# A change to a kernel

A Trainium2 kernel in raw Bass. Each change is traced through the code before it is run; then its result is given, and at the end why.

## The inputs

From the reference program:

~~~python
D_MODEL = 1024
BATCH = 1
SEQ = 256
DEPTH = 2
GRID_W = 64
CTX_LEN = 256
HEAD_DIM = 64
ATTN_SCALE = HEAD_DIM ** -0.5
BLOCK = 128
N_MIX_HEADS = D_MODEL // HEAD_DIM
A_HEADS = N_MIX_HEADS // 2
A_KV_HEADS = A_HEADS // 4
A_WINDOW = 128
B_HEADS = N_MIX_HEADS - A_HEADS
NA_KH_MAX = 8
NA_KW = 16
NA_QCOLS = 16
NA_KCOLS = 32
C_HEADS = D_MODEL // (2 * HEAD_DIM)
C_VDIM = 2 * HEAD_DIM
ROPE_THETA = 10000.0
ROPE_AXIS_DIM = HEAD_DIM // 2
FF_DIM = 256 * math.ceil(8 * D_MODEL / (3 * 256))
N_EXPERTS = 8
TOP_K = 2
EXPERT_FF = 7 * D_MODEL // 2
LN_EPS = 1e-5
N_EVEN = (DEPTH + 1) // 2
N_ODD = DEPTH // 2
DN_ALPHA = (2 * DEPTH) ** 0.25
DN_BETA = (8 * DEPTH) ** -0.25
MASK_VALUE = -1e30
A_Q = A_HEADS * HEAD_DIM
A_KV = A_KV_HEADS * HEAD_DIM
B_W = B_HEADS * HEAD_DIM
AB_SPLITS = [A_Q, A_Q + A_KV, A_Q + 2 * A_KV, A_Q + 2 * A_KV + B_W, A_Q + 2 * A_KV + 2 * B_W]
AB_IN = A_Q + 2 * A_KV + 3 * B_W
AB_OUT = A_Q + B_W
C_QK = C_HEADS * 2 * HEAD_DIM
~~~

The reference program's inputs, by name, type and shape:

~~~text
x: float32 [1, 256, 1024]
c: float32 [1, 1024]
ctx: float32 [1, 256, 1024]
c_ctx: float32 [1024]
w_mod: float32 [2, 1024, 6144]
b_mod: float32 [2, 6144]
ln_g: float32 [2, 2, 1024]
ln_b: float32 [2, 2, 1024]
w_in_ab: float32 [1, 1024, 2304]
w_out_ab: float32 [1, 1024, 1024]
sink_a: float32 [1, 8]
rpb_b: float32 [1, 8, 15, 31]
w_in_c: float32 [1, 1024, 3072]
w_out_c: float32 [1, 1024, 1024]
lam_c: float32 [1, 4, 64]
subln_c: float32 [1, 128]
w_ffn_up: float32 [1, 1024, 5632]
w_ffn_down: float32 [1, 2816, 1024]
w_router: float32 [1, 1024, 8]
w_exp_up: float32 [1, 8, 1024, 7168]
w_exp_down: float32 [1, 8, 3584, 1024]
~~~

## The kernel

This version passes the check below. Parts that the changes do not touch are left out, as marked.

~~~python
import math
from contextlib import ExitStack
import numpy as np
import concourse.bass as bass
from concourse import mybir
F32 = mybir.dt.float32
F32R = mybir.dt.float32r
U32 = mybir.dt.uint32
I32 = mybir.dt.int32
ALU = mybir.AluOpType
ACT = mybir.ActivationFunctionType
AX = mybir.AxisListType
P = 128
D = 1024
KT = D // P
SEQ = 256
CTX = 256
BLK = 4
TOK = BLK * P
DEPTH = 2
# ... lines 21 to 30 left out
FF = 2816
FT = FF // P
DU = 1 + (FT - 2) // 4
# ... lines 34 to 37 left out
ALPHA = (2 * DEPTH) ** 0.25
SCALE = HD ** -0.5
MASK = -1e30 / SCALE
LAM_INIT = 0.8 - 0.6 * math.exp(-0.3)
# ... lines 42 to 48 stand in the diff
DR = 2 * ROWS - 1
DC = 2 * NKW - 1
ZL = 2 * GRID_W - 1
C_ID, C_ROT, C_MA, C_MB, C_COS, C_SIN, C_IOTA, C_ADD = 0, 128, 256, 768, 832, 1088, 1344, 1352
C_ALL = 1354
NS = 3
BIG = 2 * P
SLOTS = BIG + NS * LANE
# ... lines 57 to 116 left out
def trunk(nc, x, ctx_in, vecs, consts, item_consts, w_mod, ln_g, ln_b, w_in_ab, w_out_ab, sink_a, rpb, w_in_c,
          w_out_c, lam_c, subln, w_up, w_down, w_router, w_eup, w_edown, out):
    ctx = ExitStack()
    with ctx:
        base = 16512
        def sb(name, shape, dt, off):
            return nc.alloc_sbuf_tensor_at(name, shape, dt, offset=base + off)
        def sem(name):
            return ctx.enter_context(nc.semaphore(name))
        K = 1024
# ... lines 127 to 133 stand in the diff
        CN = sb("CN", [P, C_ALL], F32, 112 * K)
        o = 112 * K + 5440
        assert 4 * C_ALL <= 5440
        ZERO = sb("ZERO", [P, 512], F32, o); o += 2048
        VT = sb("VT", [P, 160], F32, o); o += 640
        ST = sb("ST", [P, KT, LANE], F32, o); o += 1024
        MODC = sb("MODC", [P, DEPTH, 48, 2], F32, o); o += 768
# ... lines 141 to 143 left out
        SM = sb("SM", [P, 384], F32, o); o += 1536
        IDX = sb("IDX", [P, 2, 8], U32, o); o += 64
        R0 = 125 * K
        assert o <= R0, o
        F = sb("F", [P, KT, TOK], F32, R0)
        ROWS_PRE = sb("ROWS_PRE", [P, 2, 512], F32, R0 + 58 * K)
# ... lines 150 to 156 left out
        S = sb("S", [P, 2, 4, 512], F32, R0 + 58 * K)
        PT = sb("PT", [P, 2, 512], F32, R0 + 74 * K)
        PT0 = sb("PT0", [P, 4, 512], F32, R0 + 74 * K)
        OSB = sb("OSB", [P, D], F32, R0 + 78 * K)
        OSBX = sb("OSBX", [P, D], F32, R0 + 52 * K)
# ... lines 162 to 167 stand in the diff
        T = sb("T", [P, 2, 512], F32, R0 + 60 * K)
        GATE = sb("GATE", [P, 2, D], F32, R0 + 64 * K)
        LNR = sb("LNR", [P, 2, D], F32, R0 + 72 * K)
        TMP = sb("TMP", [P, 512], F32, R0 + 80 * K)
# ... lines 172 to 204 left out
        GS = sb("GS", [P, NS, EFT, LANE], F32, R0 + 40 * K)
# ... lines 206 to 211 left out
        CM = sb("CM", [P, CM_ALL], F32, R0 + 60 * K)
# ... lines 213 to 250 left out
        MODF = SM[:, 352:368].rearrange("p (g k) -> p g k", g=2)
        GW = SM[:, 224:240].rearrange("p (b e) -> p b e", b=2)
        PS = ctx.enter_context(nc.psum_tensor("PS", [P, 8, 512], F32))
# ... lines 254 to 262 stand in the diff
        def move_chunk(w, n0, kh):
            chunks.append(("m", w[kh * 512:(kh + 1) * 512, n0:n0 + 512].rearrange("(k p) n -> p k n", p=P)))
        wi = w_in_ab[0]
        for n0 in (0, 256, 512, 768, 1024, 1280, 1536):
            stat_chunk(wi, n0)
        move_chunk(wi, 1792, 0)
        move_chunk(wi, 1792, 1)
        C_OUT0 = len(chunks)
# ... lines 271 to 273 left out
        C_UP = len(chunks)
        for st in range(FT // 2):
            stat_chunk(w_up[0], st * 256)
            stat_chunk(w_up[0], FF + st * 256)
        C_DN = len(chunks)
# ... lines 279 to 294 left out
        loads = []
        m_next = 0
        for part in (("mod", 0), ("mod", 1), ("mod", 2), ("weight", 0), ("mod", 3), ("weight", 1),
# ... lines 298 to 308 stand in the diff
        pos = {key: i for i, key in enumerate(key for key in loads if key not in early)}
        def mod_block(n):
            return (0, 2, 1, 3)[n] if n < MOD_PRE else n % NB_MOD
        def raw(kind, c):
            if (kind, c) in early:
                return RAWF[:, c, :]
            return RAW[:, pos[kind, c] % RING, :]
        def landed(kind, c):
            if (kind, c) in early:
                return s_early[c], 16
            return s_landed[pos[kind, c] % RING], 16 * (pos[kind, c] // RING + 1)
        def kview(kind, t):
            k = {"s": 8, "m": 4, "h": 2}[kind]
            return t[:, 0:CW // 2 if kind == "h" else CW].rearrange("p (k n) -> p k n", k=k)
# ... lines 323 to 332 left out
        s_modused = sem("mod_chunk_used")
        s_hi = sem("weights_hi_ready")
        s_lo = sem("weights_lo_ready")
        s_khalf = sem("first_contraction_half_used")
        s_fold = sem("norm_rows_folded")
        s_vt = sem("vectors_transposed")
# ... lines 339 to 344 stand in the diff
        s_zp = sem("bias_pad_zeroed")
        s_zpl = sem("bias_pad_landed")
# ... lines 347 to 355 left out
        s_rope = sem("rope_done")
# ... lines 357 to 379 left out
        s_yread = sem("sublayer_out_read")
# ... lines 381 to 445 left out
        s_lam = sem("lambda_exp_input")
        s_lame = sem("lambda_exp_done")
# ... lines 448 to 454 stand in the diff
        def n_keys(l, b):
            return CTX if l == 0 and b < 2 else TOK
        def pts_before(gi):
            return 4 * gi if gi <= NG0 else 4 * NG0 + 2 * (gi - NG0)
# ... lines 459 to 468 left out
        y_read = [0, 8, 16, 20]
# ... lines 470 to 507 left out
        N_ROPE0, N_ROPE = 6, 6 + 16
        def projection(l):
# ... lines 510 to 527 left out
            c0 = 0 if l == 0 else C_IN1
# ... lines 529 to 571 left out
        def _(sp):
            sp.dma_start(VR[:, :], vecs[0:112, :]).then_inc(s_const, 16)
            sp.dma_start(VRN[:, :], vecs[112:160, :]).then_inc(s_const, 16)
            sp.dma_start(CN[:, :], consts).then_inc(s_const, 16)
            for b in range(2):
                sp.dma_start(X[:, b, :], ctx_in[0, b * P:(b + 1) * P, :]).then_inc(s_x, 16)
                sp.dma_start(X[:, 2 + b, :], x[0, b * P:(b + 1) * P, :]).then_inc(s_x, 16)
            def load_mod(m):
                l, nb, kh = m // N_MOD, mod_block(m // 2), m % 2
                sp.dma_start(raw("mod", m), w_mod[l, nb, kh]).then_inc(landed("mod", m)[0], 16)
            order_of = {v: k for k, v in pos.items()}
# ... lines 583 to 589 stand in the diff
                    kind, src = chunks[c]
                    sp.dma_start(kview(kind, raw(what, c)), src).then_inc(landed(what, c)[0], 16)
            sp.wait_ge(s_lo, C_MOE)
            sp.wait_ge(s_tab, 1)
            def load_experts(i, phase):
                e = {}
                for q, (who, what, st, h) in enumerate(order):
# ... lines 597 to 601 left out
                    if q >= MRING or not isinstance(i, int):
                        sp.wait_ge(*chunk_used(q - MRING, i))
# ... lines 604 to 607 left out
                    sp.dma_start(expert_raw(q), src.rearrange("e p n -> p (e n)")).then_inc(s_mland[q % MRING], 16)
# ... lines 609 to 614 left out
            sp.wait_ge(*chunk_used(2 - MRING, last_i + 1))
            sp.dma_start(LNR3[:, 0, :], ln_g[1, 1].partition_broadcast(P)).then_inc(s_lnr3, 16)
            sp.dma_start(LNR3[:, 1, :], ln_b[1, 1].partition_broadcast(P)).then_inc(s_lnr3, 16)
            for n, (b, half) in enumerate(((2, 0), (2, 1), (3, 0), (3, 1))):
                cols = slice(half * 512, (half + 1) * 512)
                sp.wait_ge(s_fin, n + 1)
                sp.dma_start(out[0, (b - 2) * P:(b - 1) * P, cols], X[:, b, cols]).then_inc(s_out, 16)
            sp.wait_ge(s_out, 64)
        @block.gpsimd
        def _(gp):
            gp.memset(ZP[:, :], 0.0).then_inc(s_zp, 1)
            gp.memset(ZERO[:, :], 0.0).then_inc(s_zero, 1)
            gp.memset(ST[:, :, 2:LANE], 0.0).then_inc(s_stz, 1)
# ... lines 628 to 635 left out
            gp.wait_ge(s_modused, 2 * MOD_PRE)
            rows = ZP[:, 0:ZL]
            gp.dma_start(fbias, rows.unsqueeze(1).to_broadcast([B_HEADS * DR, GRID_W, ZL])).then_inc(s_fb, 16)
# ... lines 639 to 659 left out
            for b in (2, 3):
# ... lines 661 to 666 left out
                gp.tensor_tensor(xb, xb, LNR[:, 1, :], ALU.add).then_inc(s_ln, 1)
# ... lines 668 to 671 left out
        def _(pe):
            mm = nc.tensor.matmul
# ... lines 674 to 679 left out
            nc.tensor.transpose(PS[:, 7, 112:160], VRN[:, :], CN[0:48, C_ID:C_ID + 48]).then_inc(s_vt, 1)
            def mod_columns(n, bank):
                pe.wait_ge(s_modrow, n + 1)
                for j in range(4):
                    at = (mod_block(n) * 4 + j) * 2
# ... lines 685 to 690 stand in the diff
                for k in range(4):
                    last = mm(PS[k * LANE:(k + 1) * LANE, bank, :], ST[:, kh * 4 + k, :], w[:, k, :],
                              start=(kh == 0), stop=(kh == 1))
                last.then_inc(s_modused, 1)
# ... lines 695 to 720 left out
            mod_columns(1, 2).then_inc(s_modcol, 1)
            pe.wait_ge(s_lo, 1)
            first_half(0, 0, 0, range(0, 2))
            pe.wait_ge(s_modrow, 1)
# ... lines 725 to 728 left out
            pe.wait_ge(s_modrow, 2)
            mod_half(3, 0, 7)
            mod_half(3, 1, 7)
            pe.wait_ge(s_lo, 2)
            first_half(2, 1, 0, range(0, 4))
            mod_columns(2, 3)
            mod_columns(3, 3).then_inc(s_modcol, 1)
# ... lines 736 to 754 left out
            def h_halves(h):
                for half in range(2):
                    for j in range(2):
                        b = 2 * half + j
                        pe.wait_ge(s_xh, ln_before[h - 1] + b + 1)
                        if j == 0:
                            pe.wait_ge(s_yread, y_read[h - 1] + 4 + 2 * half + 2)
                        for dt in range(KT):
                            bank, at = half_place(half, dt)
# ... lines 764 to 767 left out
            def gates(p):
                l, seg = p // 2, 2 if p % 2 == 0 else 5
                for s, st in ((0, 1), (1, 0)) if l == 0 else ((1, 0),):
                    for half in range(2):
                        for j in range(4):
                            col = MODC[:, l, seg * 8 + half * 4 + j, st:st + 1].to_broadcast([P, P])
                            last = nc.tensor.transpose(PS[:, gate_bank(p, s, half), j * P:(j + 1) * P], col, ident)
                        last.then_inc(s_gps, 1)
            def split_ready(c):
                pe.wait_ge(s_lo, c + 1)
                return c % 2
            def rope(l, i, tiles):
                for n, tt, j in rope_tiles(l, i):
                    pe.wait_ge(s_qdr, tiles)
                    if n >= 2:
                        pe.wait_ge(s_rope, n - 1)
                    mm(PS[:, 6 + n % 2, 0:SEQ], CN[:, C_ROT:C_ROT + P], tt[:, j, CTX:TOK],
                       start=True, stop=True).then_inc(s_rps, 1)
            def project(l):
# ... lines 787 to 806 left out
                def plain(n0):
                    return lambda W, w, k: kview("s", W[:, w, :])[:, k, n0:n0 + P]
                every, lat = slice(0, TOK), slice(CTX, TOK)
                if l == 0:
                    plan = ["q", "q", "a", "q", "q", "k", "k"]
# ... lines 812 to 817 stand in the diff
                        for b in range(BLK):
                            def fill(ps, b=b):
                                for k in range(KT):
                                    tk = slice(b * P, (b + 1) * P)
                                    last = mm3(ps, HH[:, k, tk], HL[:, k, tk], kview("s", WH[:, w, :])[:, k, :],
# ... lines 823 to 829 left out
                    if c > c0:
                        rope(l, c - c0 - 1, drained)
                    drained = t[0]
                    c += 1
                rope(l, c - c0 - 1, drained)
                for nh in range(1 if l == 0 else 2):
# ... lines 836 to 838 left out
                    for kh in range(2):
                        w = split_ready(c)
                        for b in range(BLK):
                            for k in range(4):
                                tk = slice(b * P, (b + 1) * P)
                                last = mm3(PS[:, tile_bank(l, t[0] + b), :], HH[:, kh * 4 + k, tk], HL[:, kh * 4 + k, tk],
                                           kview("m", WH[:, w, :])[:, k, :], kview("m", WL[:, w, :])[:, k, :],
                                           kh == 0 and k == 0, kh == 1 and k == 3)
                            if kh == 1:
# ... lines 848 to 853 stand in the diff
                gs = groups[0]
                pe.wait_ge(s_qdr, NT0)
                pe.wait_ge(s_rope, N_ROPE0)
# ... lines 857 to 887 left out
                    last.then_inc(s_ops, 1)
                scores(0, *gs[0], range(4))
# ... lines 890 to 907 stand in the diff
                    weigh(i, b, g, 1)
            def attention1():
                pe.wait_ge(s_qdr, NT0 + NT1)
                pe.wait_ge(s_rope, N_ROPE)
# ... lines 912 to 930 left out
                def weigh(i):
# ... lines 932 to 934 left out
                    pe.wait_ge(s_otr, NG0)
# ... lines 936 to 942 left out
                def turn_block(q):
                    pe.wait_ge(s_ob, q + 1)
                    pe.wait_ge(s_exp, 4 * (NG0 + NG1))
# ... lines 946 to 958 left out
                        turn_block(0)
                turn_block(1)
# ... lines 961 to 967 stand in the diff
                        pe.wait_ge(s_gate, 4 if l == 0 else 10)
                    for kh in range(2):
# ... lines 970 to 981 left out
            def ffn():
                c = C_UP
                for st in range(FT // 2):
                    if st == 1:
# ... lines 986 to 994 stand in the diff
                                    if k == 0:
                                        pe.wait_ge(s_hf, h_before[1] + KT)
                                last = mm3(PS[:, st % 2 * 4 + gu * 2 + j, :],
                                           kview("s", WH[:, w, :])[:, k, j * P:(j + 1) * P],
# ... lines 999 to 1002 left out
                pe.wait_ge(s_mul, FT - 2)
                for i, (nh, u, nk, k0) in enumerate(units):
                    w = split_ready(c)
# ... lines 1006 to 1012 stand in the diff
                        for k in range(nk):
                            last = mm3(PS[:, y_bank(1, nh, b), :], down_hi(i)[:, k, tk], down_lo(i)[:, k, tk],
                                       kview(kind, WH[:, w, :])[:, k, :], kview(kind, WL[:, w, :])[:, k, :],
                                       u == 0 and k == 0, u == DU - 1 and k == nk - 1)
                        if u == DU - 1:
# ... lines 1018 to 1046 stand in the diff
                for k in (0, 4, 1, 5, 2, 6, 3, 7):
                    if k < 4:
# ... lines 1049 to 1062 left out
                tri, one = CM[:, M_TRI:M_TRI + P], CM[:, M_ONE:M_ONE + P]
# ... lines 1064 to 1072 left out
                mm(PS[:, 2, 8:16], one, MASKS[:, 0, :], start=False, stop=True).then_inc(s_rk, 1)
                pe.wait_ge(s_pr, 1)
                mm(PS[0:NC, 3, 16:24], one[0:NC, 0:NC], CMPR, start=True, stop=True).then_inc(s_nd, 1)
                pe.wait_ge(s_pp, 1)
                mm(PS[0:NC, 3, 24:25], tri[0:NC, 0:NC], PRES, start=True, stop=True).then_inc(s_ix, 1)
# ... lines 1078 to 1080 left out
                mm(PS[0:1, 3, 72:72 + n], CM[0:NC, M_E:M_E + 1], CHOICE, start=True, stop=True).then_inc(s_tb, 1)
# ... lines 1082 to 1325 left out
        def _(act):
            fn = nc.scalar.activation
            done = [0]
            def split(upto):
                for c in range(done[0], min(upto, C_MOE)):
                    act.wait_ge(*landed("weight", c))
                    if c >= 2:
                        act.wait_ge(*used[c - 2])
                    fn(WH[:, c % 2, 0:width(c)], raw("weight", c)[:, 0:width(c)], ACT.Copy).then_inc(s_hi, 1)
                    done[0] = c + 1
            act.wait_ge(s_vtc, 1)
            for s in range(2):
                fn(ST[:, :, s], VT[:, 96 + 8 * s:104 + 8 * s], ACT.Silu).then_inc(s_silu, 1)
            def mod_row_out(n, bank):
                act.wait_ge(s_modused, 2 * n + 2)
                fn(mod_row(n), PS[:, bank, :].rearrange("p (j q) -> p j q", j=4), ACT.Copy)\
                    .then_inc(s_modrow, 1)
# ... lines 1343 to 1346 left out
            def modulate_first(half):
                act.wait_ge(s_xt, KT)
                act.wait_ge(s_modc, half + 1)
# ... lines 1350 to 1361 left out
            mod_row_out(2, 6)
            mod_row_out(3, 7)
# ... lines 1364 to 1370 stand in the diff
                        if h == 3 and s == 1:
                            continue
                        last = fn(F[:, dt, lo:lo + 256], PS[:, dt % 4, lo:lo + 256], ACT.Identity,
                                  bias=MODC[:, l, seg * 8 + dt, s:s + 1],
# ... lines 1375 to 1397 left out
            def attention0():
                gs = groups[0]
# ... lines 1400 to 1419 left out
                for i, (b, g) in enumerate(gs):
                    nk = n_keys(0, b)
                    for j in range(4):
                        n = 4 * i + j
                        act.wait_ge(s_ptp, n + 1)
# ... lines 1425 to 1432 stand in the diff
                            exps(i + 1, gs[i + 1][0], j)
                    block_hi(i)
            def attention1():
                def exps(i):
                    gi = NG0 + i
                    for j in range(4):
                        act.wait_ge(s_nm, NG0 + 4 * i + j + 1)
# ... lines 1440 to 1446 left out
                def squares(i):
                    q, g = i // 4, i % 4
                    act.wait_ge(s_osb, i + 1)
                    for h in range(2):
                        at = 2 * g + h
                        fn(TQ[:, :], osb1(q)[:, at * P:(at + 1) * P], ACT.Square,
                           accum_out=SS(q)[:, at:at + 1]).then_inc(s_sqa, 1)
# ... lines 1454 to 1479 left out
            def gates(p):
                n = (0, 4, 8, 10)[p]
                for s in ((0, 1) if p < 2 else (1,)):
                    for half in range(2):
                        act.wait_ge(s_gps, n + 1)
                        dst = GATE3 if p == 3 else GATE[:, s, :]
                        fn(dst[:, half * 512:(half + 1) * 512], PS[:, gate_bank(p, s, half), :], ACT.Copy)\
                            .then_inc(s_gate, 1)
                        n += 1
            def root_table():
                fn(SM[:, 247:248], CN[:, C_IOTA:C_IOTA + 1], ACT.Sqrt)
# ... lines 1491 to 1497 stand in the diff
                    act.wait_ge(s_rs, 4 * p + b + 1)
                    fn(X[:, b, :], X[:, b, :], ACT.Identity, bias=NMR[:, b:b + 1], scale=RS[:, b:b + 1])\
                        .then_inc(s_xh, 1)
                def modulate(half, dts):
                    for dt in dts:
                        act.wait_ge(s_hps, h_before[h] + half * KT + dt // 2 * 2 + 2)
                        bank, at = half_place(half, dt)
                        fn(F[:, dt, half * CTX:(half + 1) * CTX], PS[:, bank, at:at + CTX], ACT.Identity,
                           bias=MODC[:, l, seg * 8 + dt, 1 - half:2 - half],
                           scale=MODC[:, l, (seg + 1) * 8 + dt, 1 - half:2 - half]).then_inc(s_hf, 1)
# ... lines 1508 to 1521 left out
            def mixer(l):
# ... lines 1523 to 1528 left out
                c0 = C_OUT0 if l == 0 else C_OUT1
# ... lines 1530 to 1536 left out
            def product_hi(i):
                nh, u, nk, k0 = units[i]
                if i >= 2:
                    act.wait_ge(*used[C_DN + i - 2])
                act.wait_ge(s_mul, min(k0 + nk, FT))
                fn(down_hi(i)[:, 0:nk, :], GT[:, k0:k0 + nk, :], ACT.Copy).then_inc(s_gh, 1)
            for st in range(FT // 2):
                cg = C_UP + 2 * st
                split(cg + 2)
                for j in range(2):
# ... lines 1547 to 1549 left out
                    fn(T[:, j, :], PS[:, st % 2 * 4 + j, :], ACT.Silu).then_inc(s_silg, 1)
                    if j == 0:
                        split(cg + 3)
                split(cg + 4)
                if st == 3:
# ... lines 1555 to 1570 stand in the diff
            h_router()
            act.wait_ge(s_lp, 1)
# ... lines 1573 to 1577 left out
            def gathered(i, dt):
                act.wait_ge(s_gat, i * KT + (dt + 1))
                ps = PS[:, 7 if dt % 2 == 0 else 1, 0:SLOTS]
                shift, scale = MODC[:, 1, 24 + dt, 0:1], MODC[:, 1, 32 + dt, 0:1]
                fn(FE[:, dt, :], ps[:, 0:BIG], ACT.Identity, bias=shift, scale=scale)
                fn(FS[:, dt, :], ps[:, BIG:SLOTS], ACT.Identity, bias=shift, scale=scale).then_inc(s_gev, 1)
# ... lines 1584 to 1604 left out
            for kh in range(2):
                for dt in (4 * kh, 4 * kh + 1):
                    act.wait_ge(s_gat, 4 * kh + 2)
                    fn(FE[:, dt, :], PS[:, dt // 2, dt % 2 * BIG:(dt % 2 + 1) * BIG], ACT.Identity,
                       bias=MODC[:, 1, 24 + dt, 0:1], scale=MODC[:, 1, 32 + dt, 0:1]).then_inc(s_gev, 2)
# ... lines 1610 to 1712 left out
        def _(dve):
# ... lines 1714 to 1718 left out
            def link(ins):
                ins.then_inc(chain_sem[0], 1)
                chain[0] += 1
                dve.wait_ge(chain_sem[0], term[0] + chain[0])
            def split(upto):
                for c in range(done[0], min(upto, C_MOE)):
                    dve.wait_ge(s_hi, c + 1)
                    n = width(c)
                    v.tensor_tensor(WL[:, c % 2, 0:n], raw("weight", c)[:, 0:n], WH[:, c % 2, 0:n].bitcast(F32),
                                    ALU.subtract).then_inc(s_lo, 1)
                    done[0] = c + 1
            dve.wait_ge(s_vt, 1)
            v.tensor_copy(VT[:, :], PS[:, 7, 0:160]).then_inc(s_vtc, 1)
            dve.wait_ge(s_vtc, 1)
            for l in range(DEPTH):
                for seg in (1, 4):
# ... lines 1735 to 1748 stand in the diff
                pick = lambda t, s: t.rearrange("p (g a k s) -> p g a k s", g=2, a=2, s=s)[:, :, half, :, :]
                v.tensor_tensor(pick(MODC[:, 0, 0:16, :].rearrange("p n s -> p (n s)"), 2), pick(PS[:, bank, 0:32], 2),
                                pick(VT[:, 0:16], 1).to_broadcast([P, 2, 4, 2]), ALU.add).then_inc(s_modc, 1)
# ... lines 1752 to 1766 left out
            dve.wait_ge(s_modc, 1)
# ... lines 1768 to 1771 left out
            dve.wait_ge(s_modc, 2)
# ... lines 1773 to 1785 left out
            def fold(l, seg, j):
                g, b = (VT[:, 112 + 8 * (2 * j + r):120 + 8 * (2 * j + r)].unsqueeze(2).to_broadcast([P, KT, 2])
                        for r in range(2))
                shift, scale = (MODC[:, l, 8 * (seg + r):8 * (seg + r + 1), :] for r in range(2))
                tmp = SM[:, 368:384].rearrange("p (k s) -> p k s", s=2)
                link(v.tensor_tensor(tmp, scale, b, ALU.mult))
                link(v.tensor_tensor(shift, shift, tmp, ALU.add))
                return v.tensor_tensor(scale, scale, g, ALU.mult)
# ... lines 1794 to 1801 left out
            def spread(p, b):
# ... lines 1803 to 1806 left out
                v.tensor_tensor(xb, xb, LNR[:, 1, :], ALU.add).then_inc(s_ln, 1)
# ... lines 1808 to 1818 left out
            def attention0():
                gs = groups[0]
                n_sink = [0]
                dve.wait_ge(s_zero, 1)
                def front(gi, b, g):
                    nk = n_keys(0, b)
                    two = b >= 2
                    for j in range(4):
# ... lines 1827 to 1831 left out
                        if two:
                            add = CN[:, C_MA + (b - 2) * SEQ:C_MA + (b - 1) * SEQ] if g < 2 else \
# ... lines 1834 to 1881 left out
                link(v.tensor_scalar(LAM, LAM, -LAM_INIT, None, ALU.add))
                for i, (b, g) in enumerate(gs):
                    if i + 1 < len(gs):
# ... lines 1885 to 1899 stand in the diff
                    for j in range(4):
                        dve.wait_ge(s_sc, 4 * gi + j + 1)
# ... lines 1902 to 1917 left out
                def back(i):
                    gi, g = NG0 + i, i % 4
                    dve.wait_ge(s_ops, 2 * NG0 + i + 1)
                    r = RI(gi).rearrange("p (h i) -> p h i", i=2)
                    v.tensor_tensor(osb1(i // 4)[:, g * 256:(g + 1) * 256].rearrange("p (h d) -> p h d", h=2),
                                    PS[:, 4 + i % 2, 0:256].rearrange("p (h d) -> p h d", h=2),
                                    r[:, :, 0:1].to_broadcast([P, 2, P]), ALU.mult).then_inc(s_osb, 1)
                def mean_squares(q):
                    dve.wait_ge(s_sqa, 8 * (q + 1))
                    v.tensor_scalar(SS(q), SS(q), 1.0 / P, EPS, ALU.mult, ALU.add).then_inc(s_ssq, 1)
# ... lines 1928 to 1933 left out
                def block_lo(q):
                    b = 2 + q
                    for half in range(2):
                        dve.wait_ge(s_oth, NG0 + 2 * q + half + 1)
# ... lines 1938 to 1964 left out
            def residual_block(p, nh, b, between=None):
# ... lines 1966 to 1978 left out
                v.scalar_tensor_tensor(X[:, b, half], X[:, b, half], ALPHA, tmp[:, :],
                                       ALU.mult, ALU.add).then_inc(s_yread, 1)
                dve.wait_ge(s_yread, y_read[p] + nh * len(bs) + i + 1)
                link(v.bn_stats(ST6[:, i, nh * 6:nh * 6 + 6], X[:, b, half]))
            def norm_halves(p):
                def variance(b):
                    link(v.bn_aggr(MV[:, b, :], ST6[:, b, :]))
                    v.tensor_scalar(SV[:, b:b + 1], MV[:, b, 1:2], EPS, None, ALU.add).then_inc(s_var, 1)
# ... lines 1987 to 1998 left out
            def norm_router():
                def variance(b):
                    link(v.bn_aggr(MV[:, b, :], ST6[:, b - 2, :]))
                    v.tensor_scalar(SV[:, b:b + 1], MV[:, b, 1:2], EPS, None, ALU.add).then_inc(s_var, 1)
# ... lines 2003 to 2012 left out
                for dt in range(4, KT):
                    dve.wait_ge(s_hps, h_before[3] + 4)
                    v.tensor_scalar(F[:, dt, CTX:TOK].rearrange("p (b q) -> p b q", b=2),
                                    PS[:, 2:4, (dt - 4) * P:(dt - 3) * P], MODF[:, 1, dt:dt + 1], MODF[:, 0, dt:dt + 1],
                                    ALU.mult, ALU.add).then_inc(s_hfv, 1)
# ... lines 2018 to 2023 left out
            def mixer(l):
                for i, (c, _) in enumerate(projection(l)):
# ... lines 2026 to 2028 left out
                    if l == 1 and 2 <= i < 2 + BLK:
# ... lines 2030 to 2035 stand in the diff
                else:
                    attention1()
                c0 = C_OUT0 if l == 0 else C_OUT1
# ... lines 2039 to 2050 left out
            def product_lo(i):
                nh, u, nk, k0 = units[i]
                dve.wait_ge(s_gh, i + 1)
                if i == 1:
                    dve.wait_ge(s_up, 2 * FT)
                v.tensor_tensor(down_lo(i)[:, 0:nk, :], GT[:, k0:k0 + nk, :], down_hi(i)[:, 0:nk, :].bitcast(F32),
                                ALU.subtract).then_inc(s_gl, 1)
# ... lines 2058 to 2063 stand in the diff
                        split(cg + 4)
                    dve.wait_ge(s_silg, 2 * st + j + 1)
                    dve.wait_ge(s_up, 4 * st + 3 + j)
                    v.tensor_tensor(GT[:, 2 * st + j, :], T[:, j, :], PS[:, st % 2 * 4 + 2 + j, :],
                                    ALU.mult).then_inc(s_mul, 1)
                if 1 <= st <= BLK:
                    spread(0, st - 1)
# ... lines 2071 to 2092 stand in the diff
            v.memset(SM[:, 245:246], 0.0).then_inc(s_y, 10)
            v.memset(SM[:, 246:247], 0.0).then_inc(s_sused, SPI)
# ... lines 2095 to 2104 left out
            v.tensor_tensor(MASKS, OH[:, :, 0, :], OH[:, :, 1, :], ALU.add).then_inc(s_rm, 1)
            dve.wait_ge(s_rm, 1)
            parts = lambda m: m.rearrange("p b (e t) -> p b e t", t=PARTS)
            v.tensor_copy(parts(MASKP), MASKS.unsqueeze(3).to_broadcast([P, 2, NE, PARTS])).then_inc(s_rm, 1)
# ... lines 2109 to 2234 left out
            def phases(i):
# ... lines 2236 to 2264 left out
                def small_product(st, j):
                    gs = GS[:, j, 4 * st:4 * st + 4, :]
# ... lines 2267 to 2327 left out
def kernel(**inputs):
# ... lines 2329 to 2342 left out
    for name in INPUTS:
        a = given[name]
        arrays["in_" + name] = a
        args.append(nc.dram_tensor("in_" + name, a.shape, mybir.dt.from_np(a.dtype), kind="ExternalInput").ap())
    args.append(nc.dram_tensor("out_0", (1, SEQ, D), F32, kind="ExternalOutput").ap())
    trunk(nc, *args)
    return run_bass_kernel_spmd(nc, [arrays], core_ids=[0]).results[0]["out_0"]
~~~

## The check

Each version is built for the chip and then run in the instruction-level simulator with its race detector on. The run must end, and the outputs must be finite and agree with the reference within bounds. A version can fail by a data race, a semaphore race, a deadlock, NaN or inf, wrong values, a read of memory that it has not written, or a refusal by the build. The simulator fills memory that was never written with NaN and refuses most reads of bytes that still belong to an earlier tile. The race detector takes semaphore waits and drains, with what follows from them, as order. Queue order serves between TensorE's matmuls and transposes, except in the row-tile case below; on another engine it does not order a compute instruction's write after an earlier compute instruction's read, whatever the distance. It also counts as data races, when nothing orders them, two engines on one PSUM bank and 32-partition quadrant, reads included; two matmuls from different row tiles of one tiling mode into one bank and quadrant; and two Pool instructions in which different Q7 cores both read or both write the same 16 partitions, the cores being counted from each operand's start partition. A wait on an engine's compute instruction covers its earlier compute instructions. Most reads of SBUF or PSUM bytes last written under another tensor's name are refused, padding included.

## Change 1, to the kernel above

~~~diff
--- before.py
+++ after.py
@@ -42,7 +42,7 @@
 CW = 2048
 NB_MOD = 6 * D // 512
 N_MOD = NB_MOD * 2
-MOD_PRE, MOD_ATT, MOD_DOWN = 4, 13, (5, 2)
+MOD_PRE, MOD_IN, MOD_UP, MOD_DN = 4, 6, FT // 2, 3
 LANE = 32
 RING = 4
 MRING = 8
@@ -127,7 +127,6 @@
         X = sb("X", [P, BLK, D], F32, 0)
         HH = sb("HH", [P, KT, TOK], F32R, 16 * K)
         HL = sb("HL", [P, KT, TOK], F32R, 32 * K)
-        ROWS_AT = sb("ROWS_AT", [P, KT, TOK], F32, 32 * K)
         RAW = sb("RAW", [P, RING, CW], F32, 48 * K)
         WH = sb("WH", [P, 2, CW], F32R, 80 * K)
         WL = sb("WL", [P, 2, CW], F32R, 96 * K)
@@ -162,6 +161,8 @@
         VR = sb("VR", [112, P], F32, R0 + 62 * K)
         VRN = sb("VRN", [48, P], F32, R0 + 62 * K + 512)
         ZP = sb("ZP", [B_HEADS * DR, ZL + 1], F32, R0 + 64 * K)
+        MSUM_IN = sb("MSUM_IN", [P, 2, 2, 512], F32, R0 + 66 * K)
+        MSUM_UP = sb("MSUM_UP", [P, 2, 2, 512], F32, R0 + 64 * K)
         GT = sb("GT", [P, FT, TOK], F32, R0)
         GH = sb("GH", [P, 2, 4, TOK], F32R, R0 + 44 * K)
         GL = sb("GL", [P, 2, 4, TOK], F32R, 16 * K)
@@ -254,9 +255,13 @@
         fbias = nc.dram_tensor("bias_rows", [B_HEADS * DR, GRID_W, ZL], F32, kind="Internal").ap()
         ident = CN[:, C_ID:C_ID + P]
         def mod_row(n):
-            if n < MOD_PRE:
-                return ROWS_PRE[:, n % 2, :].rearrange("p (j q) -> p j q", j=4)
-            return ROWS_AT[:, n % 2 * 4:n % 2 * 4 + 4, TOK - P:TOK]
+            return ROWS_PRE[:, n % 2, :].rearrange("p (j q) -> p j q", j=4)
+        def mod_sum(n):
+            if n < MOD_PRE + MOD_IN:
+                return MSUM_IN[:, n % 2, :, :]
+            if n < MOD_PRE + MOD_IN + MOD_UP:
+                return MSUM_UP[:, n % 2, :, :]
+            return T
         chunks = []
         def stat_chunk(w, n0):
             chunks.append(("s", w[:, n0:n0 + 256].rearrange("(k p) n -> p k n", p=P)))
@@ -298,11 +303,16 @@
                      ("mod", 4), ("mod", 5), ("mod", 6), ("mod", 7)):
             loads.append(part)
             m_next += part[0] == "mod"
+        mod_in = {2: (8, 9), 3: (10, 11), 4: (12, 13), 5: (14,), 6: (15, 16), 7: (17,), 8: (18, 19)}
+        mod_down = {0: (42,), 1: (43,), 4: (44,), 5: (45,), 8: (46,), 9: (47,)}
+        mod_after = {i + 1: ms for i, ms in mod_in.items()}
+        mod_after.update({C_UP + 2 * st + 3: (20 + 2 * st, 21 + 2 * st) for st in range(MOD_UP)})
+        mod_after.update({C_DN + i + 2: ms for i, ms in mod_down.items()})
         for c in range(2, C_MOE):
             loads.append(("weight", c))
-            rows_here = {C_OUT0: MOD_ATT, C_DN + DU + 2: 1, C_DN + DU + 3: 1}.get(c, int(C_DN < c <= C_DN + MOD_DOWN[0]))
-            for _ in range(2 * rows_here):
-                loads.append(("mod", m_next))
+            for m in mod_after.get(c, ()):
+                assert m == m_next
+                loads.append(("mod", m))
                 m_next += 1
         assert m_next == DEPTH * N_MOD
         early = [("weight", 0), ("weight", 1)]
@@ -339,6 +349,7 @@
         s_vtc = sem("vectors_copied")
         s_silu = sem("silu_c_ready")
         s_modrow = sem("mod_row_copied")
+        s_macc = sem("mod_products_added")
         s_modcol = sem("mod_columns_in_psum")
         s_modc = sem("mod_columns_ready")
         s_zero = sem("zero_tile_ready")
@@ -448,7 +459,7 @@
         s_dve = sem("vector_chain")
         groups = [[(b, g) for b in range(4) for g in range(4)], [(b, g) for b in (2, 3) for g in range(4)]]
         NG0 = len(groups[0])
-        assert MOD_ATT <= NG0 - 3 and MOD_PRE + MOD_ATT + sum(MOD_DOWN) == DEPTH * NB_MOD
+        assert MOD_PRE + MOD_IN + MOD_UP + MOD_DN == DEPTH * NB_MOD
         g_base = [0, NG0]
         pt_base = [0, 4 * NG0]
         NPT = 4 * NG0 + 2 * len(groups[1])
@@ -583,7 +594,12 @@
             for what, c in loads:
                 if (what, c) not in early and pos[what, c] >= RING:
                     before, cb = order_of[pos[what, c] - RING]
-                    sp.wait_ge(s_lo if before == "weight" else s_modused, cb + 1)
+                    if before == "weight":
+                        sp.wait_ge(s_lo, cb + 1)
+                    elif cb < 2 * MOD_PRE:
+                        sp.wait_ge(s_modused, cb + 1)
+                    else:
+                        sp.wait_ge(s_macc, 8 * (cb - 2 * MOD_PRE + 1))
                 if what == "mod":
                     load_mod(c)
                 else:
@@ -685,6 +701,19 @@
                     last = mm(PS[:, bank, at:at + 2], mod_row(n)[:, j, :], CN[:, C_ADD:C_ADD + 2],
                               start=True, stop=True)
                 return last
+            col_batches = [2]
+            def sum_columns(n, bank):
+                pe.wait_ge(s_macc, 16 * (n - MOD_PRE + 1))
+                if bank != 1:
+                    pe.wait_ge(s_modc, col_batches[0])
+                one = CN[:, C_IOTA + 1:C_IOTA + 2]
+                for j in range(4):
+                    at = (mod_block(n) * 4 + j) * 2
+                    for s in range(2):
+                        last = mm(PS[:, bank, at + s:at + s + 1], mod_sum(n)[:, s, j * P:(j + 1) * P], one,
+                                  start=True, stop=True)
+                last.then_inc(s_modcol, 1)
+                col_batches[0] += 1
             def mod_half(n, kh, bank):
                 pe.wait_ge(*landed("mod", 2 * n + kh))
                 w = kview("m", raw("mod", 2 * n + kh))
@@ -812,6 +841,9 @@
                 else:
                     plan = ["q"] * 4 + ["k"] * 4
                 for kind in plan:
+                    if l == 0 and 4 <= c - c0 < 7:
+                        pe.wait_ge(s_rope, N_ROPE0)
+                        sum_columns(MOD_PRE + c - c0 - 4, 6)
                     w = split_ready(c)
                     if kind == "a":
                         tile(TOK, standing(w, plain(0), every))
@@ -848,6 +880,9 @@
                                 last.then_inc(s_qps, 1)
                         if kh == 0:
                             last.then_inc(s_khalf, 1)
+                        if l == 0:
+                            for n in ((7,), (8, 9))[kh]:
+                                sum_columns(n, 6)
                         c += 1
                     t[0] += BLK
             def attention0():
@@ -890,18 +925,9 @@
                 for i, (b, g) in enumerate(gs):
                     if i + 1 < len(gs):
                         scores(i + 1, *gs[i + 1], (0, 1))
-                    if 1 <= i <= MOD_ATT:
-                        if i >= 2:
-                            pe.wait_ge(s_modc, i + 1)
-                        mod_columns(MOD_PRE + i - 1, 6).then_inc(s_modcol, 1)
-                    if i < MOD_ATT:
-                        mod_half(MOD_PRE + i, 0, 7)
-                    if i + 1 < len(gs):
                         scores(i + 1, *gs[i + 1], (2, 3))
                     turn(i, b, g, 0)
                     turn(i, b, g, 1)
-                    if i < MOD_ATT:
-                        mod_half(MOD_PRE + i, 1, 7)
                     turn(i, b, g, 2)
                     turn(i, b, g, 3)
                     weigh(i, b, g, 0)
@@ -961,7 +987,7 @@
             def project_out(l):
                 c = C_OUT0 if l == 0 else C_OUT1
                 pe.wait_ge(s_otr, 16 if l == 0 else 20)
-                pe.wait_ge(s_modc, 2 + MOD_ATT + 2 * l)
+                pe.wait_ge(s_modc, 2 + MOD_IN + (MOD_UP + MOD_DN) * l)
                 gates(2 * l)
                 for nh in range(2):
                     if nh == 1:
@@ -986,9 +1012,12 @@
                         pe.wait_ge(s_hf, h_before[2])
                     if st >= 2:
                         pe.wait_ge(s_mul, 2 * (st - 1))
+                        sum_columns(MOD_PRE + MOD_IN + st - 2, st % 2 * 4 + 3)
                     for gu in range(2):
                         w = split_ready(c)
                         for j in range(2):
+                            if st >= 2 and (gu, j) == (1, 1):
+                                pe.wait_ge(s_modc, col_batches[0])
                             for k in range(KT):
                                 if (st, gu, j) == (0, 0, 0) and k % 2 == 0:
                                     pe.wait_ge(s_hr, KT + KT // 2 + k // 2 + 1)
@@ -1006,7 +1035,7 @@
                     pe.wait_ge(s_gl, i + 1)
                     if i == DU:
                         pe.wait_ge(s_gate, 8)
-                        pe.wait_ge(s_modc, 3 + MOD_ATT)
+                        pe.wait_ge(s_modc, col_batches[0])
                     kind = chunks[c][0]
                     for b in range(BLK):
                         tk = slice(b * P, (b + 1) * P)
@@ -1018,29 +1047,21 @@
                             last.then_inc(s_dn, 1)
                     if u < DU - 1:
                         last.then_inc(s_dn, 1)
-                    if i == 0:
+                    if i == 2:
                         pe.wait_ge(s_mul, FT)
+                        sum_columns(MOD_PRE + MOD_IN + MOD_UP - 2, 0)
+                        sum_columns(MOD_PRE + MOD_IN + MOD_UP - 1, 1)
+                    if i == 3:
+                        pe.wait_ge(s_modc, col_batches[0])
                         gates(1)
-                    if 1 <= i <= MOD_DOWN[0]:
-                        n = MOD_PRE + MOD_ATT + i - 1
+                    if i == 4:
                         pe.wait_ge(s_gate, 8)
-                        if i >= 3:
-                            pe.wait_ge(s_modrow, n - 1)
-                        for kh in range(2):
-                            mod_half(n, kh, i % 2)
-                        if i >= 2:
-                            mod_columns(n - 1, 2)
-                        if i == MOD_DOWN[0]:
-                            mod_columns(n, 2).then_inc(s_modcol, 1)
-                    if DU + 2 <= i < DU + 2 + MOD_DOWN[1]:
-                        n = DEPTH * NB_MOD - MOD_DOWN[1] + i - DU - 2
-                        pe.wait_ge(s_yread, y_read[1] + 3)
-                        for kh in range(2):
-                            mod_half(n, kh, 4 + n % 2)
-                    if DU + 3 <= i < DU + 3 + MOD_DOWN[1]:
-                        last = mod_columns(DEPTH * NB_MOD - MOD_DOWN[1] + i - DU - 3, 6)
-                        if i == DU + 2 + MOD_DOWN[1]:
-                            last.then_inc(s_modcol, 1)
+                        sum_columns(21, 2)
+                    if i == 8:
+                        pe.wait_ge(s_yread, y_read[1] + 4)
+                        sum_columns(22, 6)
+                    if i == 11:
+                        sum_columns(23, 6)
                     c += 1
             def router():
                 pe.wait_ge(s_wr, 16)
@@ -1364,7 +1385,6 @@
             modulate_first(1)
             def h_phase(h):
                 l, seg = h // 2, 3 * (h % 2)
-                act.wait_ge(s_modc, 4 + MOD_ATT)
                 for dt in range(KT):
                     act.wait_ge(s_hps, h_before[h] + dt + 1)
                     for s, lo in ((1, 0), (0, CTX)):
@@ -1425,8 +1445,6 @@
                         if i >= 1 and j % 2 == 0:
                             act.wait_ge(s_ops, 2 * (i - 1) + j // 2 + 1)
                         fn(PT0[:, j, 0:nk], PS[:, 2 + n % 2, 0:nk], ACT.Copy).then_inc(s_ptc, 1)
-                        if j == 1 and i < MOD_ATT:
-                            mod_row_out(MOD_PRE + i, 7)
                     if i + 1 < len(gs):
                         sinks(i + 1, gs[i + 1][1])
                         for j in range(4):
@@ -1491,7 +1509,7 @@
             def norm_halves(p):
                 h = p + 1
                 l, seg = h // 2, 3 * (h % 2)
-                act.wait_ge(s_fold, 1)
+                act.wait_ge(s_fold, p + 1)
                 def block(b):
                     act.wait_ge(s_var, 4 * p + b + 1)
                     fn(SQ[:, b:b + 1], SV[:, b:b + 1], ACT.Sqrt).then_inc(s_std, 1)
@@ -1555,16 +1573,11 @@
                     for i in range(2):
                         product_hi(i)
             for i in range(len(units)):
-                if i == 0:
-                    gates(1)
-                if 1 <= i <= MOD_DOWN[0]:
-                    mod_row_out(MOD_PRE + MOD_ATT + i - 1, i % 2)
-                if DU + 2 <= i < DU + 2 + MOD_DOWN[1]:
-                    n = DEPTH * NB_MOD - MOD_DOWN[1] + i - DU - 2
-                    mod_row_out(n, 4 + n % 2)
                 split(min(C_DN + i + 3, C_IN1 + 1))
                 if i + 2 < len(units):
                     product_hi(i + 2)
+                if i == 3:
+                    gates(1)
             root_table()
             norm_halves(1)
             mixer(1)
@@ -1735,14 +1748,28 @@
                     at = VT[:, l * 48 + seg * 8:l * 48 + seg * 8 + 8]
                     link(v.tensor_scalar(at, at, 1.0, None, ALU.add))
             mod_batches = [0]
-            def mod_columns(n0, n1, bank):
+            adds = [0]
+            def mod_products(m):
+                n, kh = divmod(m, 2)
+                w = kview("m", raw("mod", m))
+                dve.wait_ge(*landed("mod", m))
+                for k in range(4):
+                    for s in range(2):
+                        acc, by = mod_sum(n)[:, s, :], ST[:, 4 * kh + k, s:s + 1]
+                        if (kh, k) == (0, 0):
+                            ins = v.tensor_scalar(acc, w[:, k, :], by, None, ALU.mult)
+                        else:
+                            dve.wait_ge(s_macc, adds[0] - 1)
+                            ins = v.scalar_tensor_tensor(acc, w[:, k, :], by, acc, ALU.mult, ALU.add)
+                        ins.then_inc(s_macc, 1)
+                        adds[0] += 1
+            def sum_columns(n, bank):
                 mod_batches[0] += 1
                 dve.wait_ge(s_modcol, mod_batches[0])
-                l, nb = divmod(n0, NB_MOD)
-                nb, ne = nb * 4, (nb + n1 - n0) * 4
-                ps = PS[:, bank, nb * 2:ne * 2].rearrange("p (n s) -> p n s", s=2)
-                v.tensor_tensor(MODC[:, l, nb:ne, :], ps, VT[:, l * 48 + nb:l * 48 + ne].unsqueeze(2)
-                                .to_broadcast([P, ne - nb, 2]), ALU.add).then_inc(s_modc, 1)
+                l, nb = n // NB_MOD, n % NB_MOD * 4
+                ps = PS[:, bank, nb * 2:nb * 2 + 8].rearrange("p (n s) -> p n s", s=2)
+                v.tensor_tensor(MODC[:, l, nb:nb + 4, :], ps, VT[:, l * 48 + nb:l * 48 + nb + 4].unsqueeze(2)
+                                .to_broadcast([P, 4, 2]), ALU.add).then_inc(s_modc, 1)
             def first_columns(half, bank):
                 mod_batches[0] += 1
                 dve.wait_ge(s_modcol, mod_batches[0])
@@ -1885,15 +1912,11 @@
                         front(i + 1, *gs[i + 1])
                     if i >= 1:
                         block_lo(i - 1)
-                    if 1 <= i <= MOD_ATT:
-                        n = MOD_PRE + i - 1
-                        mod_columns(n, n + 1, 6)
                     if i + 1 < len(gs):
                         normalise(i + 1)
                 block_lo(NG0 - 1)
-                dve.wait_ge(s_modc, 2 + MOD_ATT)
-                fold(0, 3, 0)
-                fold(1, 0, 1).then_inc(s_fold, 1)
+                dve.wait_ge(s_modc, 2 + MOD_IN)
+                fold(0, 3, 0).then_inc(s_fold, 1)
             def attention1():
                 def front(i):
                     gi = NG0 + i
@@ -2030,6 +2053,16 @@
                         spread(1, i - 2)
                     if l == 0 and i == 5:
                         mask_biases()
+                    if l == 0 and i in (4, 5, 6):
+                        sum_columns(i, 6)
+                    if l == 0 and i == 8:
+                        sum_columns(7, 6)
+                    if l == 0:
+                        for m in mod_in.get(i, ()):
+                            mod_products(m)
+                if l == 0:
+                    sum_columns(8, 6)
+                    sum_columns(9, 6)
                 dve.wait_ge(s_rope, N_ROPE0 if l == 0 else N_ROPE)
                 if l == 0:
                     attention0()
@@ -2058,6 +2091,8 @@
             mixer(0)
             for st in range(FT // 2):
                 cg = C_UP + 2 * st
+                if st >= 2:
+                    sum_columns(MOD_PRE + MOD_IN + st - 2, st % 2 * 4 + 3)
                 split(cg + 3)
                 for j in range(2):
                     if j == 1:
@@ -2071,22 +2106,32 @@
                 if st == 5:
                     dve.wait_ge(s_mul, 2 * st + 2)
                     product_lo(0)
+                if st == 0:
+                    dve.wait_ge(s_yread, y_read[1])
+                for m in range(20 + 2 * st, 22 + 2 * st):
+                    mod_products(m)
             product_lo(1)
             for i in range(len(units)):
                 split(min(C_DN + i + 3, C_IN1 + 1))
                 if i + 2 < len(units):
                     product_lo(i + 2)
-                if i == MOD_DOWN[0] - 1:
-                    n = MOD_PRE + MOD_ATT
-                    mod_columns(n, n + MOD_DOWN[0], 2)
+                if i == 2:
+                    sum_columns(MOD_PRE + MOD_IN + MOD_UP - 2, 0)
+                    sum_columns(MOD_PRE + MOD_IN + MOD_UP - 1, 1)
+                if i == 3:
+                    fold(1, 0, 1).then_inc(s_fold, 1)
+                if i == 4:
+                    sum_columns(21, 2)
                 if i == DU:
                     dve.wait_ge(s_ln, 4)
                     residual(1, 0)
-                if i == DU + 3:
-                    n = DEPTH * NB_MOD
-                    mod_columns(n - MOD_DOWN[1], n, 6)
-                    dve.wait_ge(s_modc, 3 + MOD_ATT)
+                if i == 8:
+                    sum_columns(22, 6)
                     fold_router()
+                if i == 11:
+                    sum_columns(23, 6)
+                for m in mod_down.get(i, ()):
+                    mod_products(m)
             norm_halves(1)
             mixer(1)
             v.memset(SM[:, 244:245], 0.0).then_inc(s_blo, BPI)
~~~

### Trace

1. The hunks, in order.
- Constants: `MOD_PRE, MOD_IN, MOD_UP, MOD_DN = 4, 6, FT // 2, 3`.
- `ROWS_AT` goes. `MSUM_IN` (R0+66K..74K) and `MSUM_UP` (R0+64K..72K) come; `mod_sum` also uses `T` (R0+60K..64K).
- Load order: `mod_in`, `mod_down`, `mod_after`. New semaphore `s_macc`, with new SP ring waits.
- PE: `sum_columns` in projection 0 (bank 6), `ffn` (bank 3 or 7) and down (banks 0, 1, 2, 6). The mod work leaves attention 0, and `gates(1)` moves to i = 3.
- ACT: the `s_modc` wait in `h_phase` goes, as do later `mod_row_out` calls; `s_fold` is waited at p+1.
- DVE: `mod_products`, `sum_columns`, and `fold` split in two.

2. Counts. 4+6+11+3 = 24 = `DEPTH * NB_MOD`. Projection takes m = 8..19 (n = 4..9), `ffn` m = 20..41 (n = 10..20), down m = 42..47 (n = 21..23). `assert m == m_next` holds in that order. DVE issues m in ascending order with 8 increments each. PE's `16 * (n - MOD_PRE + 1)` is 16 for n=4 (m 8, 9), 272 for n=20 (m 41: 34·8) and 320 for n=23 (m 47: 40·8). SP's `8 * (cb - 2 * MOD_PRE + 1)` matches too. Only DVE raises `s_macc`.

3. Accumulation. Is the same-engine read of `acc` ordered? The Trainium skill's VectorE page says queue order does not make a same-engine read-after-write safe. Each add waits `s_macc, adds[0] - 1`. The last write of that `acc` was two instructions back, number `adds[0]-1` counted from one. For adds=2 the wait is 1, exactly the s=0 multiply. Closed.

4. Operands. `tensor_scalar` and `scalar_tensor_tensor` take fp32 [P,1] pointers from `ST`. ACT wrote those columns; DVE has them ordered through PE's `s_modcol`, which follows the ACT row copies. The weights view is [P,4,512] and `ST[:, 4 * kh + k]` uses the same row index as `mod_half`. The matmul has lhsT [128,128] and rhs [128,1], both fp32, summing partitions. `CN[:, C_IOTA + 1]` must be 1.0; the constants are not printed, though column 0 going into `Sqrt` fits a 0..7 iota.

5. Slots of `MSUM_IN`: n=4 slot 0, n=5 slot 1. n=6 writes slot 0 at i=4, after DVE `sum_columns(4)` waited `s_modcol` 3, so PE has read it. n=7 starts at i=5 after `sum_columns(5)`, n=8 at i=6 after `sum_columns(6)`, n=9 at i=8 after `sum_columns(7)`. `MSUM_UP`: n=12 at st=2 follows `sum_columns(10)` in the same trip; n=20 at st=10 follows n=18. `T`: m 44 at i=4 follows `sum_columns(21)`, and m 46 at i=8 follows `sum_columns(22)`. Closed.

6. Overlaps. `S` (58K..74K) is written in attention 0 after DVE has waited for columns of n=9. `MSUM_UP` covers `GATE`: at st=0 DVE waits `s_yread, y_read[1]` = 8, so the residual's gate reads are finished. ACT rewrites `GATE` only after `s_gps`, and PE's `gates(1)` comes after its reads for n=19, 20. `T`: does m 42 overwrite it while the st=10 product reads? The `s_macc` waits for m 40 and 41 are on later DVE instructions and cover that read; `s_silg` covers ACT's write. `GH` ends at 60K. The residual's `tmp`, rope scratch and `RAWF` have placements left out.

7. Projection PE/DVE order. The `s_rope` wait for 6 precedes c=4; PE issues `rope` for chunk 2 at the end of c=3. Which DVE trip finishes it is left out. PE's c=5 waits `s_modc` 3, met by DVE i=4. After kh=0, n=7 needs `s_macc` 64 (m 15, DVE i=6) and `s_modc` 5 (i=6). After kh=1, n=8 needs 80 (m 17, i=7) and `s_modc` 6 (i=8); n=9 needs 96 and `s_modc` 7, which DVE gives after the loop. No cycle appears. Bank 6 is rope's bank, drained by then; `tile_bank` is left out.

8. Ring, projection. Positions from weight 2 as 0: w2 w3 m8 m9 w4 m10 m11 w5 m12 m13 w6 m14 w7 m15 m16 w8 m17 w9 m18 m19 w10. w5 waits on m9, done at i=2; w7 on m12 (i=4); w9 on m15 (i=6); w10 on m17 (i=7). If DVE splits no further than two chunks past its own, each dependency is an earlier trip. The split call is left out.

9. Ring, `ffn`: U0..U3 m20 m21 U4 U5 m22 m23. At st=1 DVE needs U4, U5, which wait on U2, U3: closed. Down from W0: W0 W1 m40 m41 W2 m42 W3 m43 W4 W5 W6 m44 W7 m45 W8 W9 W10 m46 W11 m47. DVE i=3 splits W5, waiting on m42 (i=0); i=7 splits W9, waiting on m44 (i=4). m47 waits on W9, split at i=7. No cycle.

10. `ffn` banks. Before n=st+8, PE waits `s_mul, 2 * (st - 1)`, so DVE has read bank 3 or 7 of st-2. Before (gu, j) = (1, 1) PE waits `s_modc, col_batches[0]`, raised by DVE at the top of that st. No group is open in that bank. At st=10 the value is 8+9=17 on both sides. Closed.

11. Down banks. At i=2 `s_mul, FT` frees banks 0 and 1; n=19, 20 go there, skipping the wait for bank 1 harmlessly. At i=3 PE waits 19 = 2+6+9+2, met by DVE i=2, then runs `gates(1)`. ACT i=3 splits chunk `C_DN`+5, needing from PE only its i=3 matmuls, then copies the gates. PE i=4 waits `s_gate` 8 and uses bank 2. At i=8 PE waits `s_yread` 12, given by `residual(1, 0)` at DVE i=6, then uses bank 6; n=23 waits `s_modc` 21. The total is 22, equal to `project_out(1)`'s 2+6+14.

12. Folds. `fold(0, 3, 0)` needs n=6..9 and waits `s_modc` 8. `fold(1, 0, 1)` needs n=12..15; DVE has passed `s_macc` waits on later instructions. `fold_router` lost its wait; segments 3 and 4 of layer 1 end at n=21, summed at i=4, and m 44's `s_macc` waits cover it. Its body is left out. ACT's waits of 1 and 2 on `s_fold` match the two increments. The wait removed from `h_phase` needs nothing in its place: ACT never calls `h_phase`.

13. Attention 0. Both `scores` calls now stand under the one `if i + 1 < len(gs)`. Trips 13 and 14 of the earlier version had none of the `mod_half` calls, so the softmax chain already ran without them. After the last bank-6 read DVE only moves on; a PE reuse meets `s_modc` 8 in `project_out`, or earlier score waits.

14. Forecast: no fault found. The riskiest new access is the write of `MSUM_UP` over `GATE`, closed by `dve.wait_ge(s_yread, y_read[1])` at st=0. What remains is unseen placement (`tmp`, rope scratch, `tile_bank`) and the rope order at c=4. A pass is expected.

Verdict before the run: it passes the check (chance of passing: 77 in 100).

### Result

The version passed the check.

## Why change 1 passed

A near version deadlocked:

~~~text
DeadlockException: Deadlock detected!
simulate(): machine quiescent with 56 timeline(s) still parked — deadlock:
  core 0 I-13308: parked on SemWait { wait: SyncWait { sync_type: semaphore, id: 164, ant_name: Some("gate_rows_in_psum"), wait_mode: sem_ge_imm, wait_value: Some(5), wait_reg: None }, receive_overhead_ns: 8 }
  core 0 I-16558: parked on SemWait { wait: SyncWait { sync_type: semaphore, id: 120, ant_name: Some("weights_hi_ready"), wait_mode: sem_ge_imm, wait_value: Some(40), wait_reg: None }, receive_overhead_ns: 7 }
[cut]
~~~

From that version to this one (the hunks that bear on the fault; 4 others are left out):

~~~diff
--- before.py
+++ after.py
@@ -1051,6 +1050,7 @@
                     if i == 2:
                         pe.wait_ge(s_mul, FT)
-                        for n in (MOD_UP - 2, MOD_UP - 1):
-                            sum_columns(MOD_PRE + MOD_IN + n, 0)
+                        sum_columns(MOD_PRE + MOD_IN + MOD_UP - 2, 0)
+                        sum_columns(MOD_PRE + MOD_IN + MOD_UP - 1, 1)
+                    if i == 3:
                         pe.wait_ge(s_modc, col_batches[0])
                         gates(1)
@@ -1574,9 +1574,9 @@
                         product_hi(i)
             for i in range(len(units)):
-                if i == 2:
-                    gates(1)
                 split(min(C_DN + i + 3, C_IN1 + 1))
                 if i + 2 < len(units):
                     product_hi(i + 2)
+                if i == 3:
+                    gates(1)
             root_table()
             norm_halves(1)
@@ -2121,6 +2117,6 @@
                     product_lo(i + 2)
                 if i == 2:
-                    for n in (MOD_UP - 2, MOD_UP - 1):
-                        sum_columns(MOD_PRE + MOD_IN + n, 0)
+                    sum_columns(MOD_PRE + MOD_IN + MOD_UP - 2, 0)
+                    sum_columns(MOD_PRE + MOD_IN + MOD_UP - 1, 1)
                 if i == 3:
                     fold(1, 0, 1).then_inc(s_fold, 1)
~~~

The most fragile place is the down projection at i = 2 and 3, where PE, ACT and DVE feed each other. The chunks number 9 before `C_OUT0`, four for the output projection (its two `nh` by two `kh` trips) and 22 up, so `C_DN` is 35.

In the near version ACT ran `gates(1)` at i = 2 before `split`. It parked on `gate_rows_in_psum` 5, the first count after the four of `gates(0)`. Chunk 39 was therefore never split. DVE's i = 2 `split(C_DN+5)` needs `s_hi` 40, the other parked wait, and sits ahead of its `sum_columns`. PE's wait for those sums (not in the cut message, so likely) sits ahead of its `gates(1)`. That closes the cycle.

Now ACT reaches `if i == 3: gates(1)` only after `split` and `product_hi`. Its i = 2 split of chunk 39 needs `used` of chunk 37, unit 2, whose matmuls precede PE's sums. DVE then passes 40 and adds the columns, and PE gets `s_modc` 19 and runs `gates(1)`. Moving PE's gates alone would not help, since 19 still comes from DVE's i = 2. That is not run.

The deciding rule is from code and message: a wait holds everything later on its engine.

On a chip. No chip run of this version is shown, and a pass in the simulator leaves that open.

The trace in hindsight. The forecast was right. Step 11 decided it: it placed ACT's gates after the split and recounted 19 = 2+6+9+2 and 22 = 2+6+14, both correct. It stopped at "met by DVE i=2", without following that trip's split to `s_hi` 40 and ACT's own i = 2 split, the link that broke the near version. Step 14 instead named the write over `GATE` as riskiest. Steps 4, 6, 7, 8, 12 and 13 leaned on left-out lines: the constants, `tmp`, rope scratch, DVE's projection split, `fold_router` and score waits. The pass settles those doubts for the simulator only.

To carry over. When a change moves a wait in a pipeline where ACT splits feed DVE and DVE sums feed PE, follow each wait through every instruction queued ahead of its producer, splits included, until it ends at finished work.
